# A change to a kernel

A Trainium2 kernel in raw Bass. Each change is traced through the code before it is run; then its result is given, and at the end why.

## The inputs

From the reference program:

~~~python
D_MODEL = 1024
BATCH = 1
SEQ = 1024
DEPTH = 2
GRID_W = 64
CTX_LEN = 256
HEAD_DIM = 64
BLOCK = 128
EPS = 1e-6
ROPE_BASE = 10000.0
DIFF_HEADS = 4
DIFF_V = 2 * HEAD_DIM
SWA_Q_HEADS = 8
SWA_KV_HEADS = 2
SWA_GROUP = SWA_Q_HEADS // SWA_KV_HEADS
WINDOW = 128
MLA_HEADS = 8
MLA_Q_LORA = 512
MLA_KV_LORA = 256
MLA_NOPE = 64
MLA_ROPE = 32
MLA_QK = MLA_NOPE + MLA_ROPE
MLA_V = 64
NA_HEADS = 8
NA_ROWS_MAX = 8
NA_COLS = 16
D_FF = 4 * D_MODEL
N_EVEN = (DEPTH + 1) // 2
N_ODD = DEPTH // 2
EVEN_SPLITS = (DIFF_HEADS * 2 * HEAD_DIM, DIFF_HEADS * 2 * HEAD_DIM, DIFF_HEADS * DIFF_V,
               SWA_Q_HEADS * HEAD_DIM, SWA_KV_HEADS * HEAD_DIM, SWA_KV_HEADS * HEAD_DIM)
ODD_SPLITS = (MLA_Q_LORA, MLA_KV_LORA, MLA_ROPE,
              NA_HEADS * HEAD_DIM, NA_HEADS * HEAD_DIM, NA_HEADS * HEAD_DIM)
EVEN_IN = sum(EVEN_SPLITS)
ODD_IN = sum(ODD_SPLITS)
MIX_OUT = DIFF_HEADS * DIFF_V + SWA_Q_HEADS * HEAD_DIM
kernel_name = 'hybrid_diffusion_prefix_trunk'
~~~

The reference program's inputs, by name, type and shape:

~~~text
x: float32 [1, 1024, 1024]
c: float32 [1, 1024]
ctx: float32 [1, 256, 1024]
c_ctx: float32 [1024]
ada_w: float32 [2, 1024, 6144]
ada_b: float32 [2, 6144]
norm1_g: float32 [2, 1024]
norm2_g: float32 [2, 1024]
w_out: float32 [2, 1024, 1024]
mlp_w1: float32 [2, 1024, 4096]
mlp_w2: float32 [2, 4096, 1024]
ev_w_in: float32 [1, 1024, 2304]
diff_q_g: float32 [1, 64]
diff_k_g: float32 [1, 64]
diff_lam: float32 [1, 4, 64]
diff_subln_g: float32 [1, 128]
swa_q_g: float32 [1, 64]
swa_k_g: float32 [1, 64]
swa_sink: float32 [1, 8]
od_w_in: float32 [1, 1024, 2336]
mla_qa_g: float32 [1, 512]
mla_kva_g: float32 [1, 256]
mla_wq_up: float32 [1, 512, 768]
mla_wkv_up: float32 [1, 256, 1024]
mla_q_g: float32 [1, 96]
mla_k_g: float32 [1, 96]
na_q_g: float32 [1, 64]
na_k_g: float32 [1, 64]
na_rpb: float32 [1, 8, 15, 31]
~~~

## The kernel

This version passes the check below. Parts that the changes do not touch are left out, as marked.

~~~python
from collections import namedtuple
from contextlib import ExitStack, contextmanager
import math
import numpy as np
import concourse.bass as bass
from concourse import mybir
ALU = mybir.AluOpType
ACT = mybir.ActivationFunctionType
AX = mybir.AxisListType
F32 = mybir.dt.float32
F32R = mybir.dt.float32r
P = 128
D_MODEL = 1024
KT = D_MODEL // P
SEQ = 1024
CTX = 256
TOK = SEQ + CTX
NT = TOK // P
LT = SEQ // P
GRID_W = 64
# ... lines 21 to 27 left out
NEXT_BANK = 5
SBUF_END = 229344
VECTORS, OPENING_VECTORS = 6, 2
SLICE = 4
MLA_HEADS, MLA_QK, MLA_NOPE, MLA_ROPE, MLA_V = 8, 96, 64, 32, 64
MLA_QL, MLA_KVL = 512, 256
NA_HEADS, NA_COLS, NA_ROWS = 8, 16, 8
RPB_R, RPB_C = 2 * NA_ROWS - 1, 2 * NA_COLS - 1
PADW = 2 * GRID_W - 1
def f32(ap):
    return ap.bitcast(F32)
class Phases:
    def __init__(self, nc):
        self.nc, self.before, self.kept = nc, None, []
    @contextmanager
    def phase(self, name, sems):
        st = ExitStack()
        s = namedtuple("Semaphores", sems)(*[st.enter_context(self.nc.semaphore(f"{name}_{n}")) for n in sems.split()])
# ... lines 46 to 48 left out
        self.before = (st, s)
# ... lines 50 to 53 left out
    def end(self):
        with self.nc.Block() as block:
            @block.sync
            def _(sp):
                self.clear_before(sp)
                for sem in self.kept:
                    sp.sem_clear(sem)
        self.before[0].close()
class Ahead:
    def __init__(self, k, st, name, end):
        self.k, self.name, self.end = k, name, end
        self.near, self.far, self.bias, self.tab = [st.enter_context(k.nc.semaphore(f"{name}_{n}")) for n in ("near", "far", "bias", "tab")]
        k.phases.kept += [self.near, self.far, self.bias, self.tab]
    def tile(self, name, shape, dt=F32):
# ... lines 68 to 70 left out
class RowsAhead:
    def __init__(self, k, st, name, layer, first):
        n_tok = TOK if layer == 0 else SEQ
        self.k, self.layer, self.first = k, layer, first
        self.offset = next_free(k.nc) + 8 * n_tok * (KT + FFC // P) + 3 * 8 * KT * P
        self.rows = k.nc.alloc_sbuf_tensor_at(f"{name}_rows", [P, 4, KT // 2 * P], F32, offset=self.offset)
        self.loaded = st.enter_context(k.nc.semaphore(f"{name}_loaded"))
        k.phases.kept.append(self.loaded)
# ... lines 79 to 84 stand in the diff
        self.loader, self.bias_loader, self.table, self.sink = loader, bias, table, sink
        self.mtab = self.tile("mtab", [P, 6, P])
        self.sinks = self.tile("sinks", [P, NA_HEADS]) if sink is not None else None
        self.q, self.k_ = self.tile("q", [2 * HD, 1, TOK], F32R), self.tile("k", [2 * HD, 1, TOK], F32R)
        self.q_ext, self.k_ext = self.tile("qe", [HD + 1, TOK], F32R), self.tile("ke", [HD + 1, TOK], F32R)
        if bias is not None:
            self.raw, self.rawT = self.tile("br", [P, 2 * NA_ROWS - 2, GRID_W]), self.tile("brT", [P, NA_ROWS - 1, P])
    def load(self, sp):
        if self.sink is not None:
            sp.dma_start(self.sinks[:], self.sink.unsqueeze(0).broadcast_to([P, NA_HEADS])).then_inc(self.tab, 16)
        flat = self.table.rearrange("p m c -> p (m c)") if len(self.table.shape) == 3 else self.table
        sp.dma_start(self.mtab[:].rearrange("p m c -> p (m c)")[:, 0:flat.shape[1]], flat).then_inc(self.tab, 16)
        self.loader(sp, 0, 0, (self.q[:], self.k_[:], None, self.q_ext[0:HD], self.k_ext[0:HD]), self.near, self.far)
        if self.bias_loader is not None:
            self.bias_loader(sp, 0, 0, self.raw[:], self.rawT[:], self.bias)
class DiffAhead(Ahead):
    def __init__(self, k, st, name, end):
        super().__init__(k, st, name, end)
        self.q = [self.tile(f"q{m}", [P, TOK], F32R) for m in range(2)]
        self.k0, self.v = self.tile("k0", [P, 2, TOK], F32R), self.tile("v", [P, NT, 2 * HD])
    def load(self, sp):
        k = self.k
        sp.dma_start(f32(self.q[0][:]), k.qkA[0]).then_inc(self.near, 16)
        for part in range(2):
            for half in range(2):
                sp.dma_start(f32(self.k0[half * HD:(half + 1) * HD, part]), k.qkA[8, part * HD:(part + 1) * HD]).then_inc(self.near, 16)
        sp.dma_start(f32(self.q[1][:]), k.qkA[1]).then_inc(self.far, 16)
        sp.dma_start(self.v[:], k.vA.rearrange("(t p) d -> p t d", p=P)[:, :, 0:2 * HD]).then_inc(self.far, 16)
def next_free(nc):
    return -(-nc.sbuf_base // 32) * 32
# ... lines 115 to 135 left out
    before, after = np.where(c >= q, 0, MASKED), np.where(c <= q, 0, MASKED)
# ... lines 137 to 140 left out
    first, last = np.zeros((2, P, P), np.float32)
# ... lines 142 to 146 left out
class Core:
    def __init__(self, nc, st, ins, out):
        self.nc, self.ins, self.out = nc, ins, out
        self.phases = Phases(nc)
        def sb(name, shape, dt=F32):
            return st.enter_context(nc.sbuf_tensor(name, shape, dt))
        self.xT = sb("xT", [P, KT, TOK])
        self.rstd = sb("rstd", [P, TOK])
        self.mods = sb("mods", [P, 2, 6, KT, 2])
        self.cols, self.bcols, self.sil2 = sb("cols", [P, 48]), sb("bcols", [P, 96]), sb("sil2", [P, KT, 2])
        self.ident = sb("ident_sb", [P, P])
        self.ones = sb("ones_sb", [P, P])
        self.identr = sb("identr_sb", [P, P], F32R)
        self.onesr = sb("onesr_sb", [P, P], F32R)
        self.eps = sb("eps_sb", [P, 1])
        self.ps = st.enter_context(nc.psum_tensor("ps", [P, 8, 512], F32))
        def dram(name, shape):
            return nc.dram_tensor(name, shape, F32, kind="Internal").ap()
        self.qkA = dram("qkA", [16, P, TOK])
        self.vA = dram("vA", [TOK, 512])
        self.qkB = dram("qkB", [10, P, TOK])
        self.vB = dram("vB", [TOK, P])
        self.qkC = dram("qkC", [16, 2, MLA_QK, TOK])
        self.vC = dram("vC", [TOK, 512])
        self.qkD = dram("qkD", [16, P, TOK])
        self.vD = dram("vD", [TOK, 512])
        self.hT = [dram(f"hT{i}", [NT, P, 2, KT, P]) for i in range(2)]
# ... lines 174 to 180 stand in the diff
    with k.phases.phase("open", names) as s, ExitStack() as st:
        def sb(name, shape, dt=F32):
            return st.enter_context(nc.sbuf_tensor(name, shape, dt))
        HALF = D_MODEL // 2
# ... lines 185 to 190 stand in the diff
        tmp = sb("siltmp", [P, 16])
        cols, bcols, sil2 = k.cols, k.bcols, k.sil2
        sq, acc = sb("n0_sq", [P, 2, 2, 512]), sb("n0_acc", [P, 2, TOK])
# ... lines 194 to 200 left out
        TB, CB, AB = 0, 4, 6
# ... lines 202 to 208 left out
        with nc.Block() as block:
            @block.sync
            def _(sp):
# ... lines 212 to 218 left out
                for what, n in steps:
# ... lines 220 to 223 left out
                    else:
                        if n >= WB:
# ... lines 226 to 231 stand in the diff
                pe.wait_ge(s.rows, 80)
                pe.transpose(k.ps[:, CB, 0:48], rows[:], k.ident[0:48, 0:48])
# ... lines 234 to 260 left out
                def sums(c):
                    if c == 0:
                        pe.wait_ge(s.xcpA, NT)
                        pe.wait_ge(s.xcpD, NT)
# ... lines 265 to 372 left out
def wait_then_store(sp, sem, value, begun):
    sp.wait_ge(sem, value)
    sp.sem_inc(begun, 1)
class Unit:
    def __init__(self, c0, width, heads=0, gain=None, gain_scale=1.0, rope=False, dst=None, base=0, v=0, v_dst=None,
# ... lines 378 to 384 stand in the diff
    N = len(jobs)
    first_of = [min(n for n in range(N) if jobs[n][0] == t) for t in range(NT)]
    last_of = [max(n for n in range(N) if jobs[n][0] == t) for t in range(NT)]
    head_jobs = [n for n in range(N) if units[jobs[n][1]].heads]
    value_jobs = [n for n in range(N) if units[jobs[n][1]].v]
# ... lines 390 to 393 left out
    slices = [(j, f) for j in range(U) for f in range(KT)]
    RAW, LAG, TB, GC = 6, 2, 4, 512
    MB, AB, ACCS = (3, 3, 2) if vectors and not keeps_h else (4, 7, 1)
    SUMS = 2 if keeps_h else 3
    NW, NG = len(slices), len(vectors) * D_MODEL // GC
# ... lines 399 to 411 left out
    names = ("gains scaled ropec base fmod ht h hs0 hs1 hl0 hl1 wr0 wr1 wr2 wr3 wr4 wr5 whi wlo mm sq red y root ri u w yf hi lo "
             "tr tc qd0 qd1 vc vd0 vd1 tab std rec aacc asum modd m0")
# ... lines 414 to 423 stand in the diff
        qh = sb("qh", [P, 2, 8, 2, HD], F32R)
        stage = sb("stage", [P, 2, 8, P])
        vst = sb("vst", [P, 2, v_width]) if v_width else None
        gain = {j: sb(f"gain{j}", [P, HD]) for j in hu}
        rope_at = next_free(nc)
        rope = sb("rope", [P, 2, NT, HD]) if ropes else None
        turns = {j: sb(f"turns{j}", [P, 2, NT, HD]) for j in hu if ropes}
        w_dram = w_in.rearrange("(f p) n -> f p n", p=P)
        if NG:
            free = nc.alloc_sbuf_tensor_at(f"{name}_aacc", [P, 2, GC], F32, offset=rope_at)
            a_acc = [free[:], k.rstd[:, 0:2 * GC].rearrange("p (w n) -> p w n", w=2)][0:ACCS]
            a_dram = k.ins["ada_w"][layer].rearrange("(k p) (g n) -> g k p n", p=P, n=GC)
            a_group = [j * D_MODEL // GC + y for j in vectors for y in range(D_MODEL // GC)]
        assert ahead_of is None or nc.sbuf_base <= ahead_of.end
# ... lines 438 to 443 stand in the diff
            @block.sync
            def _(sp):
                def fetch_h(t):
                    if t >= 2:
                        sp.wait_ge(s.mm, last_of[t - 2] + 1)
                    sp.dma_start(h_tile(t), h_dram[t]).then_inc(hl[t % 2], 16)
                def store_h(t):
                    sp.wait_ge(s.h, t + 1)
                    sp.dma_start(h_dram[t], h_tile(t)).then_inc(hs[t % 2], 16)
# ... lines 453 to 457 left out
                def store_v(n):
                    t, u, x = jobs[n][0], units[jobs[n][1]], nth_value[n]
                    sp.wait_ge(s.vc, x + 1)
                    sp.dma_start(u.v_dst[t * P:(t + 1) * P], vst[:, x % 2, 0:u.v]).then_inc(vd[x % 2], 16)
                def fetch_vectors(a):
                    x = NW + a
                    if a < RAW:
                        sp.wait_ge(s.wlo, x - RAW + 1)
# ... lines 466 to 481 stand in the diff
                            sp.dma_start(rope[:], k.ins["rope64"]).then_inc(s.ropec, 16)
                    if x == KT and not keeps_h:
                        fetch_h(1)
                for n, (t, j) in enumerate(jobs):
                    if keeps_h and n == first_of[t]:
                        store_h(t)
                    if not keeps_h and n == last_of[t] and t + 2 < NT:
                        fetch_h(t + 2)
                    for m in turned_after(n):
                        store_heads(m)
                    if ahead_of is not None and n == N // 2:
# ... lines 493 to 498 stand in the diff
                    for a in slices_at(n - 1) if n else ():
                        if a + RAW < NG * KT:
                            fetch_vectors(a + RAW)
                for m in rest:
                    store_heads(m)
                for p in range(2):
# ... lines 505 to 507 left out
                    if keeps_h:
                        sp.wait_ge(hs[p], 16 * NT // 2)
            @block.tensor
            def _(pe):
                def products(n):
                    t, j = jobs[n]
                    u = units[j]
                    if n == first_of[t]:
# ... lines 516 to 522 stand in the diff
                        if n - MB in nth_value:
                            pe.wait_ge(s.vc, nth_value[n - MB] + 1)
                    c = slice(u.c0, u.c0 + u.width)
                    o = k.ps[:, n % MB, 0:u.width]
                    for f in range(KT):
                        if t == 0:
                            pe.wait_ge(s.wlo, j * KT + f + 1)
# ... lines 530 to 542 left out
                def vector_sums(g):
                    pe.wait_ge(s.aacc, 2 * (g + 1) * KT)
# ... lines 545 to 563 left out
            def _(act):
                def modulate(t, tiles):
# ... lines 566 to 568 left out
                    for f in tiles:
                        a = nc.scalar.activation(h[:, f], h[:, f], ACT.Identity, scale=k.mods[:, layer, 1, f, w:w + 1],
                                                 bias=k.mods[:, layer, 0, f, w:w + 1])
                    if tiles[-1] == KT - 1:
                        a.then_inc(s.fmod, 1)
                        act.wait_ge(s.fmod, t + 1)
                        if t >= 2:
# ... lines 576 to 585 stand in the diff
                    act.wait_ge(s.mm, n + 1)
                    if x:
                        act.wait_ge(s.red, x)
# ... lines 589 to 609 left out
                    nc.scalar.copy(stage[:, x % 2, 0:u.heads],
                                   k.ps[:, TB + 2 * (x % 2):TB + 2 * (x % 2) + 2].rearrange("p b (g q) -> p (b g) q", q=P)[:, 0:u.heads]).then_inc(s.tc, 1)
                if sums_at is not None:
# ... lines 613 to 621 stand in the diff
                    if t == 0 and j + 1 < U:
                        cut(j + 1)
                    if units[j].v:
                        values(n)
                    if units[j].heads:
# ... lines 627 to 638 left out
            def _(dve):
                def split_h(t):
                    dve.wait_ge(s.ht, t + 1)
                    nc.vector.tensor_tensor(hb[:, t % 2, 1], h[:], f32(hb[:, t % 2, 0]), ALU.subtract).then_inc(s.h, 1)
                def cut(j):
                    for f in range(KT):
                        x, u = j * KT + f, units[j]
                        c = slice(u.c0, u.c0 + u.width)
                        dve.wait_ge(s.whi, x + 1)
                        nc.vector.tensor_tensor(wl[:, f, c], raw[:, x % RAW, 0:u.width], f32(wh[:, f, c]), ALU.subtract).then_inc(s.wlo, 1)
# ... lines 649 to 683 left out
                def inverse(t):
                    if sums_at is not None and t < NT:
                        q = slice(t * P, (t + 1) * P)
                        dve.wait_ge(s.std, t * P // 512 + 1)
# ... lines 688 to 694 stand in the diff
                        dve.wait_ge(s.asum, g - ACCS + 1)
                    for w in range(2):
                        here = a_acc[g % ACCS][:, w]
                        if f == 0:
                            part = nc.vector.tensor_scalar(here, raw[:, x % RAW], k.sil2[:, f, w:w + 1], None, ALU.mult)
# ... lines 700 to 702 left out
                        part.then_inc(s.aacc, 1)
# ... lines 704 to 721 left out
                for n, (t, j) in enumerate(jobs):
                    if t == 0 and j + 1 < U:
                        cut(j + 1)
                    if n == 0:
                        if ropes:
                            dve.wait_ge(s.tab, 3 * len(hu))
                        else:
                            dve.wait_ge(s.gains, 16 * len(hu))
                            scaled = 0
                            for g in hu:
                                if units[g].gain_scale != 1.0:
                                    nc.vector.tensor_scalar(gain[g][:], gain[g][:], units[g].gain_scale, None, ALU.mult).then_inc(s.scaled, 1)
# ... lines 734 to 754 left out
            def _(pool):
# ... lines 756 to 763 left out
                def turning_tables(j, scaled):
                    if units[j].gain_scale != 1.0:
                        nc.gpsimd.tensor_scalar(gain[j][:], gain[j][:], units[j].gain_scale, None, ALU.mult).then_inc(s.scaled, 1)
# ... lines 767 to 784 left out
                if keeps_h:
                    for t in range(1, NT):
                        base(t)
class Rank:
    def __init__(self, col0, rank, extra, rank_gain, w_up, heads_gain, gain_scale, base, values):
# ... lines 790 to 796 stand in the diff
    jobs = [(t, r) for t in range(NT) for r in (0, 1) if r or t < LT]
    N = len(jobs)
    last_of = [max(n for n in range(N) if jobs[n][0] == t) for t in range(NT)]
    first_of = [min(n for n in range(N) if jobs[n][0] == t) for t in range(NT)]
# ... lines 801 to 804 left out
    slices = ([(0, f, False) for f in range(KT)] + [(1, f, False) for f in range(KT)]
              + [(0, f, True) for f in range(RT[0])] + [(1, f, True) for f in range(RT[1])])
    nth_slice = {x: n for n, x in enumerate(slices)}
    RAW, LAG = 3, 2
    IB, LB, UB, TB = (0, 7), 1, 3, 5
    names = ("gains scaled ropec hl0 hl1 wr0 wr1 wr2 whi wlo mm sql rl rli low ah alo at atc up kr kq kb ka ku kc rk kx vc "
             "sqd red y root ri yn w u yf hi lo tr tc qd0 qd1 qd2 qd3 vd")
# ... lines 812 to 823 stand in the diff
        lowT = sb("lowT", [P, 2, MLA_QL // P, P], F32R)
        kr, kturn, ksq = sb("kr", [P, 2, R]), sb("kturn", [P, 3, R]), sb("ksq", [P, R])
# ... lines 826 to 834 left out
        rope = k.rstd[:, 0:2 * NT * R].rearrange("p (c t r) -> p c t r", c=2, t=NT)
        w_dram = w_in.rearrange("(f p) n -> f p n", p=P)
        u_dram = [x.w_up.rearrange("(f p) n -> f p n", p=P) for x in ranks]
# ... lines 838 to 843 stand in the diff
            @block.sync
            def _(sp):
                def fetch_h(t):
                    if t >= 2:
                        sp.wait_ge(s.mm, last_of[t - 2] + 1)
# ... lines 849 to 856 stand in the diff
                    t, r = jobs[n]
                    for b in range(4):
                        sp.wait_ge(s.tc, batch(n, b))
                        dst = k.qkC[ranks[r].base + 2 * b:ranks[r].base + 2 * b + 2].rearrange("h a r q -> r (h a) q")
                        sp.dma_start(dst[:, :, t * P:(t + 1) * P], stage[:, b]).then_inc(qd[b], 16)
                def store_v(n):
# ... lines 863 to 872 stand in the diff
                        sp.dma_start(rope, k.ins["rope32"]).then_inc(s.ropec, 16)
                        k.phases.clear_before(sp)
                    if x == KT:
                        fetch_h(1)
# ... lines 877 to 888 left out
            @block.tensor
            def _(pe):
# ... lines 891 to 897 stand in the diff
                            pe.wait_ge(s.kr, nth_value[n - 2] + 1)
                    o = k.ps[:, IB[n % 2], 0:ranks[r].width]
                    for f in range(KT):
                        if t == 0:
                            pe.wait_ge(s.wlo, nth_slice[r, f, False] + 1)
# ... lines 903 to 915 left out
                def up_products(n):
# ... lines 917 to 922 left out
                    if t == 0:
                        pe.wait_ge(s.wlo, nth_slice[r, RT[r] - 1, True] + 1)
# ... lines 925 to 952 left out
                        up_products(n)
            @block.scalar
# ... lines 955 to 961 stand in the diff
                    x = ranks[jobs[n][1]]
                    act.wait_ge(s.mm, n + 1)
# ... lines 964 to 1042 left out
            def _(dve):
                def cut(x):
                    r, f, up = slices[x]
                    dve.wait_ge(s.whi, x + 1)
                    hi, lo = (uh[r][:, f], ul[r][:, f]) if up else (wh[r][:, f], wl[r][:, f])
                    nc.vector.tensor_tensor(lo, raw[:, x % RAW, 0:ranks[r].up if up else ranks[r].width], f32(hi),
                                            ALU.subtract).then_inc(s.wlo, 1)
# ... lines 1050 to 1066 left out
                def heads(n):
# ... lines 1068 to 1070 left out
                    src = (ups.rearrange("p (h d) -> p h d", d=MLA_NOPE + MLA_V)[:, :, 0:w] if values
# ... lines 1072 to 1077 left out
                    nc.vector.tensor_tensor(y[:, :, 0:w], src, rs[:].unsqueeze(2).broadcast_to([P, H, w]), ALU.mult).then_inc(s.y, 1)
# ... lines 1079 to 1138 left out
class BiasSpread:
    NAMES = "zero rows rowsR wide wideR turned bias"
    HR = NA_HEADS * RPB_R
    def __init__(self, k, rpb):
        self.k, self.rpb = k, rpb
# ... lines 1144 to 1177 left out
class Piece:
    def __init__(self, q, runs, masks=(), bias=None):
        self.q, self.masks, self.bias = q, masks, bias
        self.tiles, self.mm, col = [], [], 0
        for key, n in runs:
            for c in range(0, n, P):
                self.tiles.append(((key + c) // P, min(P, n - c)))
            while n:
                m = min(n, 512 - col % 512)
                if self.mm and self.mm[-1][0] + self.mm[-1][2] == col and self.mm[-1][1] + self.mm[-1][2] == key and col % 512:
                    self.mm[-1] = (self.mm[-1][0], self.mm[-1][1], self.mm[-1][2] + m)
                else:
                    self.mm.append((col, key, m))
                col, key, n = col + m, key + m, n - m
        self.width = col
# ... lines 1193 to 1214 left out
class Step:
    def __init__(self, block, key, q, n, first, last):
        self.block, self.key, self.q, self.n, self.first, self.last = block, key, q, n, first, last
# ... lines 1218 to 1229 left out
def attend(k, name, pieces, heads, load_head, parts, split, v_width, mix, mix_col, sink=None, bias=None, beside=None, ahead=None, ahead_of=None, rows_of=None):
# ... lines 1231 to 1236 left out
    V, NU, BLOCKS = 2 * NS, 2 * NQ, 2 * NB
    three = parts == "three"
    PT, LAG = 4, 3 if split else 2
# ... lines 1240 to 1243 left out
    EB, OB, TB = 5, 6, 7
# ... lines 1245 to 1247 left out
    place = [V] * NU
# ... lines 1249 to 1251 left out
        place[u] = min(first_step[b] - 3, following - max(1, NS // NQ))
# ... lines 1253 to 1267 left out
    with k.phases.phase(name, names) as s, ExitStack() as st:
        def sb(nm, shape, dt=F32):
            return st.enter_context(nc.sbuf_tensor(f"{name}_{nm}", shape, dt))
# ... lines 1271 to 1294 left out
        if bias is not None:
            BR, ND = 2 * NA_ROWS - 2, NA_ROWS - 1
            raw = [ahead.raw, sb("br", [P, BR, GRID_W])]
# ... lines 1298 to 1309 left out
        def near_loaded(eng, i, p):
            if p or ahead is None:
                eng.wait_ge(s.ld0 if p == 0 else s.ld1, i * 16 * near + 16 * near)
            elif isinstance(i, int) and i == 0:
                eng.wait_ge(ahead.near, 16 * near)
            else:
                eng.wait_ge(s.ld0, i * 16 * near)
        def far_loaded(eng, i, p):
            if p or ahead is None:
                eng.wait_ge(s.lf0 if p == 0 else s.lf1, i * 16 * far + 16 * far)
            elif isinstance(i, int) and i == 0:
                eng.wait_ge(ahead.far, 16 * (far - 1))
                eng.wait_ge(s.lf0, 16)
            else:
                eng.wait_ge(s.lf0, i * 16 * far + 16)
        def bias_loaded(eng, i, p):
            if p:
                eng.wait_ge(s.bl1, i * 6 * 16 + 6 * 16)
# ... lines 1328 to 1660 left out
def stacked_loader(qk, q_base, k_index, v_dram, v_index, v_width, n_q):
    def load(sp, i, p, places, near, far):
        if sp is None:
            return 3, 3
        q_sb, k_sb, v_sb, q_top, k_top = places
        h, kh, vh = i * 2 + p, k_index(i, p), v_index(i, p)
        if q_sb is not None:
            keys(sp, h, kh, q_sb, k_sb, q_top, k_top, near, far)
        if v_sb is not None:
            sp.dma_start(v_sb, v_dram.rearrange("(t p) d -> p t d", p=P)[:, :, bass.ds(vh * v_width, v_width)]).then_inc(far, 16)
# ... lines 1671 to 1678 left out
def parts_loader(k):
    def load(sp, i, p, places, near, far):
        if sp is None:
            return 2, 3
        q_sb, k_sb, v_sb, _, _ = places
        h = i * 2 + p
        one = lambda x: k.qkC[bass.ds(x, 1)].squeeze(0)
        for part, sem in enumerate((near, far)):
            sp.dma_start(f32(q_sb[0:MLA_QK, part, 0:SEQ]), one(h)[part, :, 0:SEQ]).then_inc(sem, 16)
            sp.dma_start(f32(k_sb[0:MLA_QK, part]), one(h + MLA_HEADS)[part]).then_inc(sem, 16)
        sp.dma_start(v_sb, k.vC.rearrange("(t p) d -> p t d", p=P)[:, :, bass.ds(h * MLA_V, MLA_V)]).then_inc(far, 16)
    return load
def bias_loader(k):
    def load(sp, i, p, place, placeT, sem):
        first_row = (i * 2 + p) * RPB_R + 1
        for q in range(2):
            sp.dma_start(place[q * GRID_W:(q + 1) * GRID_W],
                         k.bias[:, bass.ds(first_row - q, 2 * NA_ROWS - 2)]).then_inc(sem, 16)
            for key in range(2):
                first = 1 + q - key
                rows = k.biasT[:, first:first + 2 * NA_ROWS - 2].rearrange("k (d two) h c -> k d two h c", two=2)[:, :, 0]
                sp.dma_start(placeT[key * GRID_W:(key + 1) * GRID_W, :, q * GRID_W:(q + 1) * GRID_W],
                             rows[:, :, bass.ds(i * 2 + p, 1)].squeeze(2)).then_inc(sem, 16)
    return load
def attend_diff(k, name, ins, ahead, rows_of):
    nc = k.nc
    pieces = [Piece(q, [(0, TOK)]) for q in range(LT)] + [Piece(q, [(SEQ, CTX)]) for q in range(LT, NT)]
    NQ, V, PAIRS, DV = NT, 2 * NT, DIFF_HEADS // 2, 2 * HD
    names = "ld0 ld1 lm0 lm1 lf0 lf1 lam lp lr le l1 nl S mx ex r1 c mix T ev pv r0 o st0 st1"
    with k.phases.phase(name, names) as s, ExitStack() as st:
        def sb(nm, shape, dt=F32):
            return st.enter_context(nc.sbuf_tensor(f"{name}_{nm}", shape, dt))
# ... lines 1711 to 1720 left out
        TB, OB = 6, 7
# ... lines 1722 to 1732 left out
        N = PAIRS * V
# ... lines 1734 to 1923 left out
def add_gated(k, dve, layer, gate, n, bank, n_tok):
    for w, a, b in ((0, 0, SEQ), (1, SEQ, n_tok)):
        if b > a:
            x = k.xT[:, bass.ds(n, 1), a:b].squeeze(1)
            ps = k.ps[:, bank:bank + (n_tok + 511) // 512].rearrange("p b c -> p (b c)")[:, a:b]
            ins = k.nc.vector.scalar_tensor_tensor(out=x, in0=ps, scalar=k.mods[:, layer, gate, bass.ds(n, 1), w], in1=x,
                                                   op0=ALU.mult, op1=ALU.add)
    return ins
def layer_end(k, name, layer, n_tok, parts, w_out, w1, w2, ahead, subln=None, following=None):
# ... lines 1933 to 1936 left out
    C, F, U = FF // FFC, FFC // P, FFC // P + KT
    NP, NU = len(parts), len(parts) * KT
# ... lines 1939 to 1962 left out
    with k.phases.phase(name, names) as s, ExitStack() as st:
        def sb(nm, shape, dt=F32):
            return st.enter_context(nc.sbuf_tensor(f"{name}_{nm}", shape, dt))
        hh, hl = sb("hh", [P, KT, n_tok], F32R), sb("hl", [P, KT, n_tok], F32R)
# ... lines 1967 to 1971 left out
        raw = sb("raw", [P, 2, KT, P])
# ... lines 1973 to 1991 left out
        w_dram = w_out.rearrange("(f p) (n c) -> n p f c", p=P, c=P)
# ... lines 1993 to 1998 left out
        def places(e):
# ... lines 2000 to 2006 left out
        with nc.Block() as block:
            @block.sync
            def _(sp):
# ... lines 2010 to 2034 left out
                def chunk(c, first, last):
                    for e in range(U):
# ... lines 2037 to 2040 left out
                        src = w1_dram[bass.ds(c, 1), e].squeeze(0) if e < F else w2_dram[bass.ds(c, 1), e - F].squeeze(0)
# ... lines 2042 to 2057 left out
            def _(pe):
# ... lines 2059 to 2132 left out
                def modulation_sums(c, first):
                    pe.wait_ge(s.aacc, 2 * (c * KT + KT))
# ... lines 2135 to 2197 left out
            def _(act):
# ... lines 2199 to 2205 left out
                def high_rows(t):
                    fs = slice(halves(t)[0], halves(t)[-1] + 1)
                    act.wait_ge(s.T, t + 1)
                    nc.scalar.copy(hh[:, fs, t * P:(t + 1) * P], turned(t)[:, fs]).then_inc(s.hi, 1)
                def high_early(t):
                    fs = slice(early_f[0], early_f[-1] + 1)
                    act.wait_ge(s.TE, t + 1)
                    nc.scalar.copy(hh[:, fs, t * P:(t + 1) * P], turned(t)[:, fs]).then_inc(s.hiE, 1)
                def cut_out(u):
# ... lines 2215 to 2217 left out
                    nc.scalar.copy(w1h[:, u % 2], raw[:, u % 2]).then_inc(s.whi, 1)
# ... lines 2219 to 2229 left out
                def modulate(p, f):
# ... lines 2231 to 2233 left out
                    nc.scalar.activation(here, here, ACT.Identity, scale=k.mods[:, layer, 4, f, m:m + 1],
                                         bias=k.mods[:, layer, 3, f, m:m + 1]).then_inc(s.fm, 1)
                    act.wait_ge(s.fm, p * KT + f + 1)
                    nc.scalar.copy(hh[:, f, c0:c0 + w], here).then_inc(s.hh, 1)
                def cut(c, e, first):
                    wh, _, nf = places(e)
                    act.wait_ge(s.wr0 if e % 2 == 0 else s.wr1, 8 * NU + c * (8 * U) + (e // 2 + 1) * 16)
                    if first and e < 2:
                        act.wait_ge(s.mm, NU - 1 + e)
                    elif waits_for(e) >= 0 or not first:
                        act.wait_ge(s.mm, nth(c, waits_for(e)))
                    nc.scalar.copy(wh[:, e % 2], raw[:, e % 2, 0:nf]).then_inc(s.whi, 1)
# ... lines 2246 to 2312 left out
            def _(dve):
# ... lines 2314 to 2330 left out
                def low_rows(t):
                    dve.wait_ge(s.hi, t + 1)
                    fs, q = slice(halves(t)[0], halves(t)[-1] + 1), slice(t * P, (t + 1) * P)
                    nc.vector.tensor_tensor(hl[:, fs, q], turned(t)[:, fs], f32(hh[:, fs, q]), ALU.subtract).then_inc(s.lo, 1)
                def low_early(t):
                    dve.wait_ge(s.hiE, t + 1)
                    fs, q = slice(early_f[0], early_f[-1] + 1), slice(t * P, (t + 1) * P)
                    nc.vector.tensor_tensor(hl[:, fs, q], turned(t)[:, fs], f32(hh[:, fs, q]), ALU.subtract).then_inc(s.loE, 1)
                def cut_out(u):
                    dve.wait_ge(s.whi, u + 1)
                    nc.vector.tensor_tensor(w1l[:, u % 2], raw[:, u % 2], f32(w1h[:, u % 2]), ALU.subtract).then_inc(s.wlo, 1)
# ... lines 2342 to 2361 left out
                def split(p, f):
# ... lines 2363 to 2365 left out
                    nc.vector.tensor_tensor(hl[:, f, at], here, f32(hh[:, f, at]), ALU.subtract).then_inc(s.h, 1)
                def cut(c, e):
                    wh, wl, nf = places(e)
                    dve.wait_ge(s.whi, nth(c, e))
                    nc.vector.tensor_tensor(wl[:, e % 2], raw[:, e % 2, 0:nf], f32(wh[:, e % 2]), ALU.subtract).then_inc(s.wlo, 1)
# ... lines 2371 to 2412 left out
                def chunk(c, first, last):
                    for e in range(U):
# ... lines 2415 to 2428 left out
                        else:
                            dve.wait_ge(s.mm, nth(c, e))
                            add_gated(k, dve, layer, 5, e - F, SB * (e % 2), n_tok).then_inc(s.x, 1)
# ... lines 2432 to 2444 left out
                def modulation_part(c, f, first):
                    dve.wait_ge(s.aw, 16 * (c * KT + f + 1))
                    if f:
                        dve.wait_ge(s.aacc, 2 * (c * KT + f))
# ... lines 2449 to 2452 left out
                    for w in range(2):
# ... lines 2454 to 2458 left out
                        part.then_inc(s.aacc, 1)
# ... lines 2460 to 2482 left out
def trunk(nc, out, **ins):
    with ExitStack() as st:
        k = Core(nc, st, ins, out)
        ev = ins["ev_w_in"][0]
        load_b = stacked_loader(k.qkB, 0, lambda i, p: 8 + i // 2, k.vB, lambda i, p: i // 2, HD, TOK)
        load_d = stacked_loader(k.qkD, 0, lambda i, p: i * 2 + p + 8, k.vD, lambda i, p: i * 2 + p, HD, SEQ)
        ahead_b = HeadAhead(k, st, "hb", SBUF_END, load_b, ins["wtab"], sink=ins["swa_sink"][0])
# ... lines 2490 to 2503 stand in the diff
               ahead=ahead_b, ahead_of=ahead_a)
        attend_diff(k, "aa", ins, ahead_a, rows_0)
        layer_end(k, "e0", 0, TOK, [(0, 512), (512, 512), (1024, 256)], ins["w_out"][0], ins["mlp_w1"][0], ins["mlp_w2"][0], rows_0,
                  subln=ins["diff_subln_g"][0], following=ins["ada_w"][1])
        od = ins["od_w_in"][0]
# ... lines 2509 to 2519 stand in the diff
               "two", True, HD, k.mix[1], 512, bias=bias_loader(k), ahead=ahead_d, rows_of=rows_1)
        layer_end(k, "e1", 1, SEQ, [(0, 512), (512, 512)], ins["w_out"][1], ins["mlp_w1"][1], ins["mlp_w2"][1], rows_1)
        k.phases.end()
# ... lines 2523 to 2538 left out
~~~

## The check

Each version is built for the chip and then run in the instruction-level simulator with its race detector on. The run must end, and the outputs must be finite and agree with the reference within bounds. A version can fail by a data race, a semaphore race, a deadlock, NaN or inf, wrong values, a read of memory that it has not written, or a refusal by the build. The simulator fills memory that was never written with NaN and refuses most reads of bytes that still belong to an earlier tile.

## Change 1, to the kernel above

~~~diff
--- before.py
+++ after.py
@@ -79,6 +79,21 @@
     def load(self, sp):
         rows = self.k.mix[self.layer].rearrange("(t p) d -> p t d", p=P)
         sp.dma_start(self.rows[:], rows[:, 0:4, self.first * P:(self.first + KT // 2) * P]).then_inc(self.loaded, 16)
+class WeightsAhead:
+    def __init__(self, k, st, name, layer, slices, place, with_h=True):
+        self.k, self.layer, self.slices, self.with_h = k, layer, slices, with_h
+        self.raw = k.nc.alloc_sbuf_tensor_at(f"{name}_raw", [P, len(slices), place], F32, offset=next_free(k.nc))
+        self.hb = k.nc.alloc_sbuf_tensor_at(f"{name}_hb", [P, 2, 2, KT, P], F32R, offset=next_free(k.nc) + 12288) if with_h else None
+        self.places = [self.raw[:, x, 0:src.shape[1]] for x, src in enumerate(slices)]
+        self.loaded = st.enter_context(k.nc.semaphore(f"{name}_loaded"))
+        k.phases.kept.append(self.loaded)
+    def load(self, sp):
+        if self.with_h:
+            sp.dma_start(f32(self.hb[:, 0].rearrange("p a f q -> p (a f q)")), self.k.hT[self.layer][0].rearrange("p a f q -> p (a f q)")).then_inc(self.loaded, 16)
+        for place, src in zip(self.places, self.slices):
+            sp.dma_start(place, src).then_inc(self.loaded, 16)
+    def wait(self, eng):
+        eng.wait_ge(self.loaded, 16 * (len(self.slices) + self.with_h))
 class HeadAhead(Ahead):
     def __init__(self, k, st, name, end, loader, table, sink=None, bias=None):
         super().__init__(k, st, name, end)
@@ -174,7 +189,7 @@
         self.mix = [dram(f"mix{i}", [TOK, D_MODEL]) for i in range(2)]
         self.bias = dram("rpb_bias", [GRID_W, NA_HEADS * RPB_R, GRID_W])
         self.biasT = dram("rpb_biasT", [GRID_W, RPB_R + 1, NA_HEADS, GRID_W])
-def opening(k):
+def opening(k, next_weights):
     nc, i = k.nc, k.ins
     names = ("consts rows rowsT cols ones neg e1 inv silu sh xin0 xin1 xin2 xin3 xTd xcpA xcpD "
              "aw0 aw1 aw2 ada rowcp colT modd m0 sq acc sum root")
@@ -185,6 +200,7 @@
         HF = HALF // P
         N_HALVES = OPENING_VECTORS * D_MODEL // HALF
         XB, WB = 4, 3
+        sb("ahead", [P, 3072])
         rows = sb("rows", [48, P])
         brows = sb("brows", [96, P])
         sil = sb("sil", [P, 16])
@@ -226,6 +242,7 @@
                             sp.wait_ge(s.ada, n - WB + 1)
                         c = (n % 2) * HALF
                         sp.dma_start(aw[:, n % WB], ada_w[n // 2, :, :, c:c + HALF]).then_inc(aw_sem[n % WB], 16)
+                next_weights.load(sp)
             @block.tensor
             def _(pe):
                 pe.wait_ge(s.consts, 16)
@@ -378,7 +395,7 @@
                  latents=False):
         self.c0, self.width, self.heads, self.gain, self.gain_scale = c0, width, heads, gain, gain_scale
         self.rope, self.dst, self.base, self.v, self.v_dst, self.latents = rope, dst, base, v, v_dst, latents
-def project(k, name, layer, w_in, col0, n_cols, units, keeps_h, sums_at=None, vectors=(), ahead_of=None):
+def project(k, name, layer, w_in, col0, n_cols, units, keeps_h, sums_at=None, vectors=(), ahead_of=None, begun=None, next_weights=None):
     nc = k.nc
     U = len(units)
     jobs = [(t, j) for t in range(NT) for j in range(U) if t < LT or not units[j].latents]
@@ -414,10 +431,12 @@
     with k.phases.phase(name, names) as s, ExitStack() as st:
         def sb(nm, shape, dt=F32):
             return st.enter_context(nc.sbuf_tensor(f"{name}_{nm}", shape, dt))
+        raw = sb("wraw", [P, RAW, 512])
+        hb = sb("hb", [P, 2, 2, KT, P], F32R)
         wh, wl = sb("wh", [P, KT, n_cols], F32R), sb("wl", [P, KT, n_cols], F32R)
-        raw = sb("wraw", [P, RAW, 512])
         h = sb("hfull", [P, KT, P]) if keeps_h else None
-        hb = sb("hb", [P, 2, 2, KT, P], F32R)
+        if begun is not None:
+            raw, hb = begun.raw, hb if begun.hb is None else begun.hb
         sq, y = sb("sqh", [P, 512]), sb("yh", [P, 2, 512])
         w_, u_ = (sb("w_", [P, 512]), sb("u_", [P, 512])) if ropes else (None, None)
         rs = sb("rsh", [P, 8])
@@ -438,6 +457,20 @@
         h_dram = k.hT[layer].rearrange("t p a f q -> t p (a f q)")
         wr = (s.wr0, s.wr1, s.wr2, s.wr3, s.wr4, s.wr5)
         hs, hl, qd, vd = (s.hs0, s.hs1), (s.hl0, s.hl1), (s.qd0, s.qd1), (s.vd0, s.vd1)
+        def raw_loaded(eng, x):
+            if begun is None:
+                eng.wait_ge(wr[x % RAW], 16 * (x // RAW + 1))
+            elif x < RAW:
+                begun.wait(eng)
+            else:
+                eng.wait_ge(wr[x % RAW], 16 * (x // RAW))
+        def h_loaded(eng, t):
+            if begun is None or t % 2:
+                eng.wait_ge(hl[t % 2], 16 * (t // 2 + 1))
+            elif t == 0:
+                begun.wait(eng)
+            else:
+                eng.wait_ge(hl[0], 16 * (t // 2))
         def h_tile(t):
             return f32(hb[:, t % 2].rearrange("p a f q -> p (a f q)"))
         with nc.Block() as block:
@@ -466,16 +499,17 @@
                     else:
                         sp.wait_ge(s.aacc, 2 * (a - RAW + 1))
                     sp.dma_start(raw[:, x % RAW], a_dram[a_group[a // KT], a % KT]).then_inc(wr[x % RAW], 16)
-                if not keeps_h:
+                if not keeps_h and begun is None:
                     fetch_h(0)
                 for x, (j, f) in enumerate(slices):
                     if x >= RAW:
                         sp.wait_ge(s.wlo, x - RAW + 1)
                     u = units[j]
-                    sp.dma_start(raw[:, x % RAW, 0:u.width], w_dram[f, :, col0 + u.c0:col0 + u.c0 + u.width]).then_inc(wr[x % RAW], 16)
+                    if x >= RAW or begun is None:
+                        sp.dma_start(raw[:, x % RAW, 0:u.width], w_dram[f, :, col0 + u.c0:col0 + u.c0 + u.width]).then_inc(wr[x % RAW], 16)
                     if x == RAW - 1:
                         k.phases.clear_before(sp)
-                    if x == 3:
+                    if x == (3 if begun is None else RAW):
                         for j in hu:
                             sp.dma_start(gain[j][:], units[j].gain.unsqueeze(0).broadcast_to([P, HD])).then_inc(s.gains, 16)
                         if ropes:
@@ -493,6 +527,13 @@
                         ahead_of.load(sp)
                     if units[j].v:
                         store_v(n)
+                    if next_weights is not None and n == first_of[NT - 1] + 1:
+                        sp.wait_ge(s.wlo, NW)
+                        if NG:
+                            sp.wait_ge(s.aacc, 2 * NG * KT)
+                        sp.wait_ge(s.mm, last_of[NT - 2] + 1)
+                        sp.wait_ge(hs[0], 16 * NT // 2)
+                        next_weights.load(sp)
                     if n == U - 1:
                         for a in range(min(RAW, NG * KT)):
                             fetch_vectors(a)
@@ -516,7 +557,7 @@
                         if keeps_h:
                             pe.wait_ge(s.h, t + 1)
                         else:
-                            pe.wait_ge(hl[t % 2], 16 * (t // 2 + 1))
+                            h_loaded(pe, t)
                     if n >= MB:
                         if n - MB in nth_head:
                             pe.wait_ge(s.y, nth_head[n - MB] + 1)
@@ -576,10 +617,10 @@
                             act.wait_ge(s.mm, last_of[t - 2] + 1)
                             act.wait_ge(hs[t % 2], 16 * (t // 2))
                         nc.scalar.copy(hb[:, t % 2, 0], h[:]).then_inc(s.ht, 1)
-                def cut(j):
-                    for f in range(KT):
+                def cut(j, fs=range(KT)):
+                    for f in fs:
                         x, u = j * KT + f, units[j]
-                        act.wait_ge(wr[x % RAW], 16 * (x // RAW + 1))
+                        raw_loaded(act, x)
                         nc.scalar.copy(wh[:, f, u.c0:u.c0 + u.width], raw[:, x % RAW, 0:u.width]).then_inc(s.whi, 1)
                 def squares(n):
                     u, x = units[jobs[n][1]], nth_head[n]
@@ -613,9 +654,11 @@
                     for c, (c0, n) in enumerate(token_chunks(TOK)):
                         nc.scalar.activation(k.rstd[:, c0:c0 + n], k.ps[:, sums_at + c, 0:n], ACT.Sqrt, bias=k.eps[:],
                                              scale=1.0 / D_MODEL).then_inc(s.std, 1)
+                first = range(3 if keeps_h and begun is not None else 0)
+                cut(0, first)
                 if keeps_h:
                     modulate(0, range(KT))
-                cut(0)
+                cut(0, range(len(first), KT))
                 if keeps_h:
                     modulate(1, range(KT // 2))
                 for n, (t, j) in enumerate(jobs):
@@ -688,7 +731,7 @@
                         nc.vector.reciprocal(k.rstd[:, q], k.rstd[:, q]).then_inc(s.rec, 1)
                 def vector_part(a):
                     x, g, f = NW + a, a // KT, a % KT
-                    dve.wait_ge(wr[x % RAW], 16 * (x // RAW + 1))
+                    raw_loaded(dve, x)
                     if f:
                         dve.wait_ge(s.aacc, 2 * a)
                     elif g >= ACCS:
@@ -790,7 +833,7 @@
         self.rank, self.extra, self.col0, self.rank_gain, self.w_up = rank, extra, col0, rank_gain, w_up
         self.heads_gain, self.gain_scale, self.base, self.values = heads_gain, gain_scale, base, values
         self.width, self.up = rank + extra, w_up.shape[1]
-def project_low_rank(k, name, layer, w_in, q, kv):
+def project_low_rank(k, name, layer, w_in, q, kv, begun):
     nc = k.nc
     H, D, R = MLA_HEADS, MLA_QK, MLA_ROPE
     ranks = (q, kv)
@@ -812,12 +855,13 @@
     with k.phases.phase(name, names) as s, ExitStack() as st:
         def sb(nm, shape, dt=F32):
             return st.enter_context(nc.sbuf_tensor(f"{name}_{nm}", shape, dt))
+        raw = sb("raw", [P, RAW, 1024])
+        hb = sb("hb", [P, 2, 2, KT, P], F32R)
         wh = [sb(f"wh{r}", [P, KT, x.width], F32R) for r, x in enumerate(ranks)]
         wl = [sb(f"wl{r}", [P, KT, x.width], F32R) for r, x in enumerate(ranks)]
         uh = [sb(f"uh{r}", [P, RT[r], x.up], F32R) for r, x in enumerate(ranks)]
         ul = [sb(f"ul{r}", [P, RT[r], x.up], F32R) for r, x in enumerate(ranks)]
-        raw = sb("raw", [P, RAW, 1024])
-        hb = sb("hb", [P, 2, 2, KT, P], F32R)
+        raw, hb = begun.raw, begun.hb
         lsum, lr = sb("lsum", [P, 1]), sb("lr", [P, 1])
         low = sb("low", [P, MLA_QL])
         lowc = sb("lowc", [P, 2, MLA_QL], F32R)
@@ -838,6 +882,16 @@
         h_dram = k.hT[layer].rearrange("t p a f q -> t p (a f q)")
         ups = k.ps[:, UB:UB + 2].rearrange("p b c -> p (b c)")
         wr, hl, qd = (s.wr0, s.wr1, s.wr2), (s.hl0, s.hl1), (s.qd0, s.qd1, s.qd2, s.qd3)
+        def raw_loaded(eng, x):
+            if x < RAW:
+                begun.wait(eng)
+            else:
+                eng.wait_ge(wr[x % RAW], 16 * (x // RAW))
+        def h_loaded(eng, t):
+            if t == 0:
+                begun.wait(eng)
+            else:
+                eng.wait_ge(hl[t % 2], 16 * ((t + 1) // 2))
         def batch(n, b):
             return n * 4 + b + 1
         with nc.Block() as block:
@@ -849,8 +903,7 @@
                     sp.dma_start(f32(hb[:, t % 2].rearrange("p a f q -> p (a f q)")), h_dram[t]).then_inc(hl[t % 2], 16)
                 def fetch_w(x):
                     r, f, up = slices[x]
-                    if x >= RAW:
-                        sp.wait_ge(s.wlo, x - RAW + 1)
+                    sp.wait_ge(s.wlo, x - RAW + 1)
                     src = u_dram[r][f] if up else w_dram[f, :, ranks[r].col0:ranks[r].col0 + ranks[r].width]
                     sp.dma_start(raw[:, x % RAW, 0:ranks[r].up if up else ranks[r].width], src).then_inc(wr[x % RAW], 16)
                 def store(n):
@@ -863,10 +916,10 @@
                     t, x = jobs[n][0], nth_value[n]
                     sp.wait_ge(s.vc, x + 1)
                     sp.dma_start(k.vC[t * P:(t + 1) * P], vst[:]).then_inc(s.vd, 16)
-                fetch_h(0)
                 for x in range(len(slices)):
-                    fetch_w(x)
-                    if x == 2:
+                    if x >= RAW:
+                        fetch_w(x)
+                    if x == RAW:
                         for r in range(2):
                             sp.dma_start(rgain[r], ranks[r].rank_gain.unsqueeze(0).broadcast_to([P, ranks[r].rank])).then_inc(s.gains, 16)
                             sp.dma_start(gain[r], ranks[r].heads_gain.unsqueeze(0).broadcast_to([P, D])).then_inc(s.gains, 16)
@@ -891,7 +944,7 @@
                 def products(n):
                     t, r = jobs[n]
                     if n == first_of[t]:
-                        pe.wait_ge(hl[t % 2], 16 * (t // 2 + 1))
+                        h_loaded(pe, t)
                     if n >= 2:
                         pe.wait_ge(s.low, n - 1)
                         if n - 2 in nth_value:
@@ -955,7 +1008,7 @@
             def _(act):
                 def cut(x):
                     r, f, up = slices[x]
-                    act.wait_ge(wr[x % RAW], 16 * (x // RAW + 1))
+                    raw_loaded(act, x)
                     dst = uh[r][:, f] if up else wh[r][:, f]
                     nc.scalar.copy(dst, raw[:, x % RAW, 0:ranks[r].up if up else ranks[r].width]).then_inc(s.whi, 1)
                 def low_rank(n):
@@ -2490,14 +2543,18 @@
         ahead_a = DiffAhead(k, st, "ha", ahead_b.end)
         rows_0, rows_1 = RowsAhead(k, st, "h0", 0, KT // 2), RowsAhead(k, st, "h1", 1, 0)
         ahead_d = HeadAhead(k, st, "hd", SBUF_END, load_d, ins["ntab"], bias=bias_loader(k))
-        opening(k)
+        rows_of = lambda w, f: w[f * P:(f + 1) * P]
+        weights_a = WeightsAhead(k, st, "wa", 0, [rows_of(ev, f)[:, 0:512] for f in range(6)], 512)
+        weights_c = WeightsAhead(k, st, "wc", 1, [rows_of(ins["od_w_in"][0], f)[:, 0:MLA_QL] for f in range(3)], 1024)
+        weights_b = WeightsAhead(k, st, "wb", 0, [rows_of(ev, f)[:, 1536:2048] for f in range(6)], 512, with_h=False)
+        opening(k, weights_b)
         project(k, "pb", 0, ev, 1024, 1280, [
             Unit(512, 512, 8, ins["swa_q_g"][0], HD ** -0.5, True, k.qkB, 0),
             Unit(1024, 256, 2, ins["swa_k_g"][0], 1.0, True, k.qkB, 8, v=128, v_dst=k.vB),
-            Unit(0, 512, v=512, v_dst=k.vA)], keeps_h=True, vectors=(2, 3))
+            Unit(0, 512, v=512, v_dst=k.vA)], keeps_h=True, vectors=(2, 3), begun=weights_b, next_weights=weights_a)
         project(k, "pa", 0, ev, 0, 1024, [
             Unit(0, 512, 8, ins["diff_q_g"][0], HD ** -0.5, True, k.qkA, 0),
-            Unit(512, 512, 8, ins["diff_k_g"][0], 1.0, True, k.qkA, 8)], keeps_h=False, ahead_of=ahead_b, vectors=(4, 5))
+            Unit(512, 512, 8, ins["diff_k_g"][0], 1.0, True, k.qkA, 8)], keeps_h=False, ahead_of=ahead_b, vectors=(4, 5), begun=weights_a)
         attend(k, "ab", window_pieces(), 8,
                load_b,
                "two", False, HD, k.mix[0], 512, sink=ins["swa_sink"][0], beside=BiasSpread(k, ins["na_rpb"][0]),
@@ -2509,11 +2566,11 @@
         project(k, "pd", 1, od, MLA_QL + MLA_KVL + MLA_ROPE, 1536, [
             Unit(0, 512, 8, ins["na_q_g"][0], HD ** -0.5, False, k.qkD, 0, latents=True),
             Unit(512, 512, 8, ins["na_k_g"][0], 1.0, False, k.qkD, 8),
-            Unit(1024, 512, v=512, v_dst=k.vD)], keeps_h=True, sums_at=NEXT_BANK)
+            Unit(1024, 512, v=512, v_dst=k.vD)], keeps_h=True, sums_at=NEXT_BANK, next_weights=weights_c)
         project_low_rank(k, "pc", 1, od,
             Rank(0, MLA_QL, 0, ins["mla_qa_g"][0], ins["mla_wq_up"][0], ins["mla_q_g"][0], MLA_QK ** -0.5, 0, False),
             Rank(MLA_QL, MLA_KVL, MLA_ROPE, ins["mla_kva_g"][0], ins["mla_wkv_up"][0], ins["mla_k_g"][0], 1.0,
-                 MLA_HEADS, True))
+                 MLA_HEADS, True), weights_c)
         attend(k, "ac", [Piece(q, [(0, TOK)]) for q in range(LT)], MLA_HEADS, parts_loader(k), "three", True, MLA_V, k.mix[1], 0, ahead_of=ahead_d)
         attend(k, "ad", neighbour_pieces(), NA_HEADS,
                load_d,
~~~

### Trace

1. The hunks in order.
- `WeightsAhead`: SBUF views at `next_free` (raw) and `next_free + 12288` (hb), plus one kept semaphore each.
- `opening`: reserves `sb("ahead", [P, 3072])` and ends its sync stream with `next_weights.load(sp)`.
- `project`: allocates `raw` and `hb` first and may replace them by `begun`'s. It adds `raw_loaded` and `h_loaded`, skips the first six fetches, moves the gain loads to x == RAW and inserts a next-weights load at `first_of[NT - 1] + 1`. ACT cuts three slices before `modulate(0)`.
- `project_low_rank`: the same with RAW = 3, and gains after `fetch_w(3)`.
- `trunk`: wb is loaded in the opening for pb, wa in pb for pa, wc in pd for pc.

2. Addresses. wa and wb raw are 6 x 512 x 4 = 12288 bytes; wc raw is 3 x 1024 x 4 = 12288. hb is 2 x 2 x 8 x 128 x 4 = 16384. Both phase functions now allocate `raw` (12288) and then `hb` first, from the same base that `trunk` saw. Core's tensors end at a small unaligned size (`eps` is 4 bytes), and `next_free` rounds up to 32. Allocations are padded in the same way, so the views coincide. If a placed tensor moved `sbuf_base`, the placements near SBUF_END would already leave the phases no room. Does the opening overlap wb? `ahead` is 3072 x 4 = 12288 bytes and is its first printed allocation. It covers wb exactly, and wb has no hb.

3. Space. `project` and `project_low_rank` only reorder their tensors. The opening grows by 12 KiB. Its full total is not printed, but the visible pieces (about 48 KiB resident, three 16 KiB weight slots, 18 KiB of sums) stay far below 224 KiB.

4. Contents. pb's first unit has c0 = 512 with col0 = 1024, so columns 1536 to 2047: wb takes `[:, 1536:2048]`. pa's first unit has columns 0 to 511: wa takes `[:, 0:512]`. pc slices 0 to 2 are rank 0, f = 0..2, columns 0 to 511: wc matches, at the front of 1024-wide slots. The hb load uses the order `p (a f q)` of tile 0, as `h_tile` does. Operands are plain fp32 DMAs with equal shapes, issued from sync.

5. Semaphore counts. wb has 6 DMAs and waits for 16 * (6 + False) = 96. wa has 7 and waits for 112; wc has 4 and waits for 64. Each is a full count, which is what the Trainium skill's DMA page asks for before data counts as landed. In `project`, x = 6 waits wr0 >= 16, the first increment; x = 12 waits 32. pb's first vector slice is x = 24, which waits 64: x = 6, 12, 18 and 24 make four increments. In pa, h tile 1 waits hl1 >= 16, tile 2 hl0 >= 16 and tile 8 hl0 >= 64, after tiles 2, 4, 6 and 8. In pc, t = 1 gives 16 * 1, t = 2 gives 16 * 1, t = 3 gives 32 and t = 9 gives 80 on hl1. All agree.

6. Does the wa load overwrite live bytes in pb? N = 30, `first_of[9]` = 27, so it sits at n = 28. The lines are `sp.wait_ge(s.wlo, NW)` with NW = 24, `sp.wait_ge(s.aacc, 2 * NG * KT)` = 64, `s.mm` >= `last_of[8] + 1` = 27 and `hs[0]` >= 80. wlo 24 means every weight slice was read by DVE, and by ACT before it through whi. aacc 64 means all 32 vector slices were read. mm 27 ends PE's reads of tile 8 in hb slot 0. hs[0] = 80 is five stores (tiles 0, 2, 4, 6, 8), which ends the DMA reads of that slot and also lands hT tile 0, the source of the load. Tile 9 lives in slot 1, which the load does not touch. No race is found here.

7. Can that wait deadlock? SP stops at n = 28 before its `slices_at(27)` refill. The body of `slices_at` is left out. The refill runs six slices ahead, so fetches 0 to 31 are out if slice 25 is in job 26 or earlier. An even spread of 32 slices over jobs 3 to 29 puts 28 slices behind by then. Under such a spread, what remains needs DVE, PE and ACT to run on through job 29. `store_v(28)` stands before the inserted block, so vst is not held: value job 29 is x = 19 and needs x = 17 (job 26) stored. Head job 27 is x = 18 and needs the stage of x = 16 (job 24), stored around n = 26 with LAG 2. PE job 29 needs bank 1 from job 25, whose y and vc need only SP work issued before n = 28. Nothing printed closes a cycle, but the spread itself is unseen.

8. pd: latents drop unit 0 for t >= 8, so jobs number 28 and `first_of[9] + 1` = 27 is the last. NG = 0 skips aacc. The same wlo, mm and hs waits hold, and tile 8's jobs end at 25. `store_v(27)` is issued first. wc's hb load reads hT[1][0] after hs[0] reaches 80.

9. ACT's split cut in pb: `cut(0, range(3))`, `modulate(0)`, then f = 3..7. The whi increments keep slice order, so DVE's `whi >= x + 1` still means slice x. In pd and pa `first` is empty and `cut(0, range(0, KT))` is the old call.

10. Moved gain loads. They used to be issued with no wait; now they follow `sp.wait_ge(s.wlo, 1)`. Could their reader stand in front of the first cut? In `project`, DVE's wait for `s.tab` or `s.gains` is at n == 0, after the opening cuts. Pool's tables wait for gains. Pool's last printed loop does base(1..9) after the tables, so base(0) appears to stand before them. ACT gives whi = 1 before any base wait, and DVE's first cut needs only that unless `split_h(0)` precedes it, in which case base(0) feeds it. A cycle would need base(0) behind the tables, which the separate loop from 1 speaks against. In pc the gain readers are in left-out lines; a DVE or ACT wait for gains ahead of cut 0 would hang, and nothing printed shows one.

11. `clear_before`. In `project` it stays at x == RAW - 1; in pc it comes after fetch 3. The previous phase's SP still waits for qd, vd and hs. The new `loaded` semaphores are not in the phase set: they are kept and cleared only in `end`, after the waits on them. Three more semaphores are few against the 256 on the core, of which some are reserved.

12. Tile 1 of pa and pc is fetched at x == KT into hb slot 1, after the phase boundary and the hs[1] wait. Skipping `fetch_h(0)` is covered by `h_loaded`'s `begun.wait`. rope aliases (`rope_at`, rstd) are still written before `s.tab` or `ropec` is waited for, and vector parts start later.

13. Weighing. No certain fault appears in addresses, columns, counts or reuse. The riskiest access is the wa load over pb's live raw and hb; it is closed by the four waits of step 6. The remaining risk is a hang from the unseen `slices_at` spread or from gain readers placed before the first cut. The forecast is a pass.

Verdict before the run: it passes the check (chance of passing: 77 in 100).

### Result

The version passed the check. It also gave the right result on a Trainium2 chip.

## Why change 1 passed

A near version read memory that it had not written, or went out of bounds:

~~~text
RuntimeError: Attempt to read data for sbuf tensor pb_wraw (id: 51) accessed memory that's potentially conflicting with
  - wb_raw_72 (line 85, 
~~~

From that version to this one:

~~~diff
--- before.py
+++ after.py
@@ -83,12 +83,12 @@
     def __init__(self, k, st, name, layer, slices, place, with_h=True):
         self.k, self.layer, self.slices, self.with_h = k, layer, slices, with_h
-        raw = k.nc.alloc_sbuf_tensor_at(f"{name}_raw", [P, 3072], F32, offset=next_free(k.nc))
-        self.h = k.nc.alloc_sbuf_tensor_at(f"{name}_h", [P, 2 * KT * P], F32, offset=next_free(k.nc) + 12288) if with_h else None
-        self.places = [raw[:, x * place:x * place + src.shape[1]] for x, src in enumerate(slices)]
+        self.raw = k.nc.alloc_sbuf_tensor_at(f"{name}_raw", [P, len(slices), place], F32, offset=next_free(k.nc))
+        self.hb = k.nc.alloc_sbuf_tensor_at(f"{name}_hb", [P, 2, 2, KT, P], F32R, offset=next_free(k.nc) + 12288) if with_h else None
+        self.places = [self.raw[:, x, 0:src.shape[1]] for x, src in enumerate(slices)]
         self.loaded = st.enter_context(k.nc.semaphore(f"{name}_loaded"))
         k.phases.kept.append(self.loaded)
     def load(self, sp):
         if self.with_h:
-            sp.dma_start(self.h[:], self.k.hT[self.layer][0].rearrange("p a f q -> p (a f q)")).then_inc(self.loaded, 16)
+            sp.dma_start(f32(self.hb[:, 0].rearrange("p a f q -> p (a f q)")), self.k.hT[self.layer][0].rearrange("p a f q -> p (a f q)")).then_inc(self.loaded, 16)
         for place, src in zip(self.places, self.slices):
             sp.dma_start(place, src).then_inc(self.loaded, 16)
@@ -436,4 +436,6 @@
         wh, wl = sb("wh", [P, KT, n_cols], F32R), sb("wl", [P, KT, n_cols], F32R)
         h = sb("hfull", [P, KT, P]) if keeps_h else None
+        if begun is not None:
+            raw, hb = begun.raw, hb if begun.hb is None else begun.hb
         sq, y = sb("sqh", [P, 512]), sb("yh", [P, 2, 512])
         w_, u_ = (sb("w_", [P, 512]), sb("u_", [P, 512])) if ropes else (None, None)
@@ -860,4 +862,5 @@
         uh = [sb(f"uh{r}", [P, RT[r], x.up], F32R) for r, x in enumerate(ranks)]
         ul = [sb(f"ul{r}", [P, RT[r], x.up], F32R) for r, x in enumerate(ranks)]
+        raw, hb = begun.raw, begun.hb
         lsum, lr = sb("lsum", [P, 1]), sb("lr", [P, 1])
         low = sb("low", [P, MLA_QL])
~~~

The easiest place to break is the hand-over between phases. The opening's `next_weights.load(sp)` writes six slices through `wb_raw`, and `pb` then reads them in `cut`. `pb` also reserves the same bytes as `raw = sb("wraw", [P, RAW, 512])`.

The simulator refuses most reads, under another tensor's name, of bytes that still belong to one tensor. This rule comes from the check and the message. In the near version `raw` stayed `pb_wraw`, and the run stopped on a read of `pb_wraw` that conflicts with `wb_raw`. The reading instruction is not named; it is likely ACT's copy of slice 0.

The line that prevents this is `raw, hb = begun.raw, hb if begun.hb is None else begun.hb`, with `raw, hb = begun.raw, begun.hb` in `project_low_rank`. The class supports it by shaping `self.raw` as `[P, len(slices), place]` and `self.hb` as `[P, 2, 2, KT, P]` in F32R, so in the phases given `begun` every fetch, cut and vector part uses the writer's handle, and so do the matmuls' reads of `hb` in `pa` and `pc`. `pb` keeps its own `hb`, because `weights_b` has `with_h=False` and its ACT and DVE fill that tile.

Reuse of the bytes is ordered as well. Before `wa` is loaded, sync waits for `s.wlo` at 24, `s.aacc` at 64, `s.mm` at 27 and `hs[0]` at 80. These cover the last readers of the slices and of `hb` slot 0.

The trace in hindsight. The forecast was right, but the trace missed the main risk. Step 2 showed that the addresses coincide and never asked under which tensor name the bytes are read. Step 13 named the `wa` load as the riskiest access, while the near version failed on the handle of the `wb` slices.

Steps 5 and 6 carried the rest, and their counts recompute correctly. Step 2 assumed the allocator's padding. Steps 7 and 10 rested on left-out lines: the spread of `slices_at`, and where the gains are first waited for. The pass settles both feared hangs, since the simulator run and the chip run each ended with right results.

To carry over. When a load made ahead places data in bytes that a later phase also reserves, check that the reader uses the writer's tensor handle as well as the same address, and that the last readers of those bytes are waited for before the load.
